# A change to a kernel

A Trainium2 kernel in raw Bass. Each change is traced through the code before it is run; then its result is given, and at the end why.

## The inputs

From the reference program:

~~~python
D_MODEL = 1024
BATCH = 1
SEQ = 256
DEPTH = 2
HEAD_DIM = 64
MOBA_HEADS = 8
SWA_HEADS = 8
SWA_KV_HEADS = 2
MOBA_WIDTH = MOBA_HEADS * HEAD_DIM
SWA_WIDTH = SWA_HEADS * HEAD_DIM
SWA_KV_WIDTH = SWA_KV_HEADS * HEAD_DIM
MIX_WIDTH = MOBA_WIDTH + SWA_WIDTH
IN_WIDTH = 3 * MOBA_WIDTH + SWA_WIDTH + 2 * SWA_KV_WIDTH
MOBA_BLOCK = 256
MOBA_TOPK = 3
MOBA_Q_CHUNK = 32
SWA_WINDOW = 128
D_FF = -(-8 * D_MODEL // (3 * 256)) * 256
ROPE_THETA = 10000.0
EPS = 1e-6
NEG_INF = -1e30
SPLIT_OFFSETS = [MOBA_WIDTH, 2 * MOBA_WIDTH, 3 * MOBA_WIDTH,
                 3 * MOBA_WIDTH + SWA_WIDTH, 3 * MOBA_WIDTH + SWA_WIDTH + SWA_KV_WIDTH]
kernel_name = "hymba_moba_swa_sink_sandwich_trunk"
_drawn_inputs = setup_inputs
def setup_inputs(seed: int = 0) -> dict:
    key = jax.random.key(seed)
    ks = jax.random.split(key, 16)
    f32 = jnp.float32
    def nrm(k, shape, scale):
        return jax.random.normal(k, shape, f32) * scale
    def gain(k, width):
        return 1.0 + 0.05 * jax.random.normal(k, (DEPTH, width), f32)
    return {
        "x": jax.random.normal(ks[0], (BATCH, SEQ, D_MODEL), f32),
        "w_in": nrm(ks[1], (DEPTH, D_MODEL, IN_WIDTH), D_MODEL ** -0.5),
        "b_in": nrm(ks[2], (DEPTH, IN_WIDTH), 0.02),
        "w_out": nrm(ks[3], (DEPTH, MIX_WIDTH, D_MODEL), MIX_WIDTH ** -0.5),
        "g_attn_pre": gain(ks[4], D_MODEL),
        "g_attn_post": gain(ks[5], D_MODEL),
        "g_moba_out": gain(ks[6], MOBA_WIDTH),
        "g_swa_out": gain(ks[7], SWA_WIDTH),
        "attn_sinks": nrm(ks[8], (DEPTH, SWA_HEADS), 0.5),
        "g_ffn_pre": gain(ks[9], D_MODEL),
        "g_ffn_post": gain(ks[10], D_MODEL),
        "w_gate": nrm(ks[11], (DEPTH, D_MODEL, D_FF), D_MODEL ** -0.5),
        "w_up": nrm(ks[12], (DEPTH, D_MODEL, D_FF), D_MODEL ** -0.5),
        "w_down": nrm(ks[13], (DEPTH, D_FF, D_MODEL), D_FF ** -0.5),
    }
def setup_inputs(seed=0):
    import zlib
    import numpy as np
    out = dict(_drawn_inputs(seed))
    spreads = {}
    factors = {'attn_sinks': 3.348}
    for name, (base, spread) in spreads.items():
        noise = np.random.default_rng([zlib.crc32(name.encode()), seed]).standard_normal(out[name].shape)
        drawn = base * np.exp(spread * noise) if base else spread * noise
        out[name] = __import__('jax').numpy.asarray(drawn.astype(out[name].dtype))
    for name, factor in factors.items():
        out[name] = (out[name] * factor).astype(out[name].dtype)
    return out
~~~

## The kernel

This version passes the check below. Parts that the changes do not touch are left out, as marked.

~~~python
from contextlib import ExitStack
import concourse.bass as bass
from concourse import mybir
F32 = mybir.dt.float32
F32R = mybir.dt.float32r
BF16 = mybir.dt.bfloat16
ACT = mybir.ActivationFunctionType
ALU = mybir.AluOpType
AX = mybir.AxisListType
P = 128
D = 1024
T = 2
SEQ = P * T
HEAD = 64
HEADS = 8
GROUP = HEADS * HEAD
KV = 2 * HEAD
IN = 4 * GROUP + 2 * KV
# ... lines 19 to 23 left out
MOBA, SWA = 0, 1
BLOCK = 2048
BLOCKS = [("in", 0, 8, 3 * GROUP + GROUP, 256)]
for col in (3 * GROUP, GROUP, 0, 2 * GROUP):
# ... lines 28 to 52 left out
PROJ_COLS = [(4 * GROUP, 256), (3 * GROUP, BANK), (GROUP, BANK), (0, BANK), (2 * GROUP, BANK)]
# ... lines 54 to 70 left out
def completes(b, t):
# ... lines 72 to 78 left out
    return [("proj", (b + 1) // 2, t)] if m == "in" else [(m, col // BANK, t)]
ROUNDS = [(0, (0, 1, 2, 3)), (1, (0, 1)), (1, (2, 3))]
class Order:
    def __init__(self, names):
        self.names = list(names)
        self.at = {n: i for i, n in enumerate(self.names)}
        self.n = len(self.names)
        self.said = 0
    def tick(self, name):
        assert self.names[self.said % self.n] == name, (self.names[self.said % self.n], name)
        self.said += 1
    def before(self, L, name):
        return L * self.n + self.at[name]
    def done(self, L, name):
        return L * self.n + self.at[name] + 1
HOLDS = [[] for _ in range(8)]
for ci in range(5):
    for t in range(T):
        if (ci, t) != (0, 1):
            HOLDS[2 - 2 * t + ci % 2].append(("proj", ci, t))
# ... lines 99 to 105 left out
        HOLDS[2 - 2 * t].append(("gate" if c < LAST else "both", c, t))
        if c < LAST:
            HOLDS[3 - 2 * t].append(("up", c, t))
for c in range(2):
    HOLDS[2 + c].append(("down", 0, c))
    HOLDS[c].append(("down", 1, c))
for j in range(2):
    HOLDS[4 + j].append(("ht", 0, j, 1))
    for g in (SWA, MOBA):
        for r in range(3 if g == SWA else 2):
# ... lines 116 to 122 stand in the diff
def trunk(nc, x_in, b_in, g_attn_pre, g_attn_post, g_moba, g_swa, sinks_in,
          g_ffn_pre, g_ffn_post, w_blocks, rope_in, first_lead_in, first_rest_in, second_in, out):
    depth = b_in.shape[0]
    with ExitStack() as ctx:
        def sb(name, shape, dt=F32):
            return ctx.enter_context(nc.sbuf_tensor(name, shape, dt))
        def sem(name):
# ... lines 130 to 136 stand in the diff
        gain_a = gains[:, 0:D]
        gain_ffn = gains[:, D:2 * D]
        bias = gain_ffn.rearrange("p (a n) -> p a n", a=2)
        gain_b = sb("gain_b", [P, D])
        work = sb("work", [P, 11, BANK])
        stage = work[:, 0, :]
        roped = {(ci, t): work[:, 1 + (T * ci + t - T) % 3, :] for ci in range(1, 4) for t in range(T)}
        probs, probsT = ({(g, r): work[:, (at - 4 if (g, r) == (MOBA, 2) else at):][:, 0:2, :]
                          for g in (SWA, MOBA) for r in range(3)} for at in (4, 6))
        o = [work[:, 8 + t, :] for t in range(T)]
# ... lines 147 to 154 left out
        xT = [[first_group[k // 2][:, (6 * t + k % 2) * P:(6 * t + k % 2 + 1) * P] for k in range(D // P)]
              for t in range(T)]
        still = work[:, 9, :].bitcast(BF16)
        silu = [work[:, 2 + t, :] for t in range(T)]
        f = [work[:, 8 + t, :] for t in range(T)]
        squares = [work[:, 6 + t, :] for t in range(T)]
        crossed = [work[:, 4 + t, :] for t in range(T)]
        with ExitStack() as mixers:
            def mixer_sb(name, shape):
                return mixers.enter_context(nc.sbuf_tensor(name, shape, F32))
# ... lines 165 to 171 stand in the diff
        ident = sb("ident", [P, P])
        masks = sb("masks", [P, 4, P], BF16)
        rope = sb("rope", [P, 2, T, HEAD // 2])
        cos, sin = rope[:, 0], rope[:, 1]
        sinks = sb("sinks", [P, 2, 4])
        neg_max = sb("neg_max", [P, 2, T, 2, 4])
        row_sum = sb("row_sum", [P, 2, T, 2, 4])
        neg_sinks = sb("neg_sinks", [P, 2, 4])
        sink_exp = sb("sink_exp", [P, 2, 4])
        norms = sb("norms", [P, 16])
# ... lines 182 to 184 left out
        constants = sb("constants", [P, 2])
        minus_half, eps = constants[:, 0:1], constants[:, 1:2]
        junk = [[squares[t].bitcast(BF16) for t in range(T)], [rope_tmp.bitcast(BF16)] * T]
        bank = [ctx.enter_context(nc.psum_tensor(f"bank{b}", [P, BANK], F32)) for b in range(8)]
# ... lines 189 to 211 left out
        full = [sem(f"full{b}") for b in range(8)]
        drained = [sem(f"drained{b}") for b in range(8)]
        hiT_ready = sem("hiT_ready")
        x_ready = sem("x_ready")
        rows_ready = sem("rows_ready")
        squares_x = sem("squares_x")
        rstd_x_ready = sem("rstd_x_ready")
        squares_y = sem("squares_y")
        rstd_y_ready = sem("rstd_y_ready")
        rotated = sem("rotated")
        max_ready = sem("max_ready")
        sink_arg_ready = sem("sink_arg_ready")
        neg_sinks_ready = sem("neg_sinks_ready")
        sink_exp_ready = sem("sink_exp_ready")
        probsT_used = sem("probsT_used")
# ... lines 227 to 232 stand in the diff
        half_ready = sem("half_ready")
        squares_ready = [sem(f"squares_ready{t}") for t in range(T)]
        crossed_in = sem("crossed_in")
        f_hi_ready = sem("f_hi_ready")
        last_silu_ready = sem("last_silu_ready")
        f_lo_ready = sem("f_lo_ready")
        s_added = sem("s_added")
        s_hi_ready = sem("s_hi_ready")
        s_lo_ready = sem("s_lo_ready")
        sums_ready = sem("sums_ready")
# ... lines 243 to 246 left out
        pool_step = sem("pool_step")
        dve_step = sem("dve_step")
        HELD = [Order(names) for names in HOLDS]
# ... lines 250 to 254 left out
        O_READY, R_O, O_SCALED = (Order(groups) for _ in range(3))
        later = [(1, 1), (2, 0), (2, 1), (3, 0), (3, 1)]
        turns = [(0, 0), (1, 0), (0, 1)] + later
        def turned(L, key):
            return len(turns) * L + turns.index(key) + 1
        rounds = [(g, r) for g in (SWA, MOBA) for r in range(3)]
        MAX = Order([(g, r, j) for g, r in rounds for j in range(2)])
        PV = Order([(g, r, j) for g, r in rounds for j in range(2) if r == 1 or j == 0])
        SINK_ARG, SINK_EXP = Order([0, 1]), Order([0, 1])
        HIT = Order([("ht", 0, 0, 0), ("ht", 0, 0, 1), ("ht", 0, 1, 0), ("ht", 0, 1, 1), ("mix", SWA, 0),
                     ("mix", SWA, 1), ("mix", MOBA, 0), ("mix", MOBA, 1), ("ht", 1, 0, 0), ("ht", 1, 0, 1),
                     ("ht", 1, 1, 0), ("ht", 1, 1, 1)])
        F_PARTS = Order([(c, t) for c in range(FFN_CHUNKS) for t in range(T)])
        def transposed(name):
# ... lines 269 to 274 stand in the diff
            return L * FFN_CHUNKS + c + 1
        def f_view(c, t):
            return crossed[t][:, 0:f_blocks(c) * P].rearrange("p (i k b) -> p k i b", i=4, b=32)
        def f_odd(c, t, u):
            return crossed[t].rearrange("p (i k u b) -> p u k i b", i=4, u=2, b=32)[:, u]
        def fast_pairs(c):
            return min(2, FAST - 2 * c)
        def f_tiles(s, c, t):
            if c == 0:
                return fT[s][:, 4 * t:4 + 2 * t, :]
            if c == 1:
                return fT[s][:, 14 + 4 * t:18 + 3 * t, :]
            if c == 2:
                return fT[s][:, 25 + 4 * t:29 + 4 * t, :]
            if c < LAST:
                return fX[s][:, 8 * (c - 3) + 4 * t:8 * (c - 3) + 4 * t + 4, :]
            return actT[s][:, 0:f_blocks(c), tokens(t)]
        def s_tiles(s, c):
            return fT[s][:, 6:14, :] if c == 0 else fT[s][:, 21:25, :]
# ... lines 294 to 308 left out
        def tokens(t):
            return slice(t * P, (t + 1) * P)
# ... lines 311 to 314 left out
        def _(sp):
# ... lines 316 to 332 left out
            def projected(L, ci, t):
                name = ("proj", ci, t)
                place_free(drained[BANK_OF[name]], HELD[BANK_OF[name]].done(L, name) + 1)
# ... lines 336 to 351 left out
            for L in range(depth):
                for b in LOADED[RAW + 1:]:
                    load_block(L, b)
                    if b == 6:
                        place_free(rows_ready, ROWS.done(L, (0, 1)))
                        sp.dma_start(gain_a[:, 0:GROUP], broadcast(g_moba[L], GROUP)).then_inc(gain_a_in, 16)
                        sp.dma_start(gain_a[:, GROUP:D], broadcast(g_swa[L], GROUP)).then_inc(gain_a_in, 16)
# ... lines 359 to 384 left out
            sp.dma_start(out[0, tokens(0), :], x[:, 0, :]).then_inc(out_done, 16)
            for c in range(2):
                sp.wait_ge(half_ready, c + 1)
                cols = slice(c * BANK, (c + 1) * BANK)
                sp.dma_start(out[0, tokens(1), cols], x[:, 1, cols]).then_inc(out_done, 16)
            sp.wait_ge(out_done, 16 * 3)
        @block.gpsimd
        def _(pool):
# ... lines 393 to 396 left out
            for t in range(T):
                for half in range(2):
                    b = BANK_OF["ht", 0, t, half]
                    HELD[b].tick(("ht", 0, t, half))
                    pool.sem_inc(full[b], 1)
                    pool.sem_inc(drained[b], 1)
                    HIT.tick(("ht", 0, t, half))
                    pool.sem_inc(hiT_ready, 1)
                ROWS.tick((0, t))
# ... lines 406 to 420 left out
            def link(L, ins):
                n_step[0] += 1
                ins.then_inc(pool_step, 1)
                pool.wait_ge(pool_step, n_step[0])
            def rms_x(L, ph, t):
# ... lines 426 to 430 left out
                R_X.tick((ph, t))
            def rms_y(L, ph, t):
# ... lines 433 to 440 left out
                else:
                    pool.wait_ge(squares_y, SQ_Y.done(L, (ph, t, 1)))
                    link(L, nc.gpsimd.tensor_tensor(ss_y[:, t, 0:1], ss_y[:, t, 0:1], ss_y[:, t, 1:2], ALU.add))
                nc.gpsimd.tensor_tensor(rstd_y[:, t:t + 1], ss_y[:, t, 0:1], minus_half, ALU.pow
                                        ).then_inc(rstd_y_ready, 1)
                R_Y.tick((ph, t))
            def rms_o(L, g, t):
                b = BANK_OF["pv", g, t]
                pool.wait_ge(drained[b], HELD[b].done(L, ("pv", g, t)) + 1)
                link(L, nc.gpsimd.tensor_tensor(ss_o[:, t:t + 1], ss_o[:, t:t + 1], eps, ALU.add))
# ... lines 451 to 456 stand in the diff
                if L or c:
                    pool.wait_ge(f_lo_ready, F_PARTS.before(L, (c, 0)))
                if 0 < c <= FAST_CHUNKS:
                    pool.wait_ge(s_added, FAST_CHUNKS * L + c)
                n = 32 * f_blocks(c)
                for i in range(4):
                    for j in range(4):
                        ins = nc.gpsimd.tensor_copy(work[32 * j:32 * j + 32, 4:6, i * n:(i + 1) * n],
                                                    work[32 * i:32 * i + 32, 6:8, j * n:(j + 1) * n])
                ins.then_inc(crossed_in, 1)
            pool.wait_ge(const_ready, 8)
            rms_x(0, 0, 0)
# ... lines 469 to 475 stand in the diff
                rms_x(L, 1, 0)
                rms_y(L, 0, 1)
                rms_x(L, 1, 1)
                for c in range(FFN_CHUNKS):
                    exchange(L, c)
                rms_y(L, 1, 0)
                if L < depth - 1:
                    rms_x(L + 1, 0, 0)
                rms_y(L, 1, 1)
                if L < depth - 1:
# ... lines 486 to 488 left out
        def _(act):
            def hi(L, b, wait=True):
# ... lines 491 to 499 left out
                elif completes(last % NB, T - 1):
                    name = completes(last, T - 1)[-1]
                    act.wait_ge(full[BANK_OF[name]], HELD[BANK_OF[name]].done(L, name))
                elif wait:
                    act.wait_ge(block_used, USED.done(L, last % NB) + (USED.n if last >= 0 else 0))
                if m == "sum":
                    nc.scalar.activation(w["h"][:, slot(L, b), :].rearrange("p (a n) -> p a n", a=2), sums_of(k0 // 2),
                                         ACT.Copy).then_inc(hi_ready, 1)
                else:
                    at = BANK if m == "raw" else 0
                    nc.scalar.activation(w["h"][:, slot(L, b), at:], raw[:, r, at:], ACT.Copy).then_inc(hi_ready, 1)
            def hi_early(b, p):
                cols = early_cols(b, p)
                act.wait_ge(group_in[p] if b == 0 else part_in.get((b, p), raw_in[b]), 16)
                nc.scalar.activation(w["h"][:, b, cols], raw[:, b, cols] if b else first_raw[p], ACT.Copy
                                     ).then_inc(hi_part.get((b, p), hi_ready), 1)
            def hiT_early(t, k0, k1):
                for k in range(k0, k1):
                    act.wait_ge(group_in[k // 2], 16)
                    nc.scalar.activation(actT["h"][:, k, tokens(t)], xT[t][k], ACT.Copy, scale=gT[:, k:k + 1]
                                         ).then_inc(hiT_first[t], 1)
            def after(L, b):
                for c in freed_by(b):
                    hi(L, c)
            def hiT(L, name):
                b = BANK_OF[name]
                dst, k, nk, t = transposed(name)
                act.wait_ge(full[b], HELD[b].done(L, name))
                nc.scalar.activation(dst["h"][:, k:k + nk, tokens(t)],
# ... lines 529 to 534 stand in the diff
                F_PARTS.tick((c, t))
            def hi_s(L, c):
                act.wait_ge(s_added, FAST_CHUNKS * L + c + 1)
                nc.scalar.activation(s_tiles("h", c), s_raw(c).rearrange("p s k n -> p (s k) n"), ACT.Copy
                                     ).then_inc(s_hi_ready, 1)
            def keep_m1(L):
                act.wait_ge(block_used, USED.done(L, FIRST_LATE - 2) + USED.n)
                nc.scalar.activation(m1_sum, products[0][:], ACT.Copy).then_inc(m1_kept, 1)
            def sum_x(L, ph, t):
                into = junk[ph][t] if (L, ph) != (0, 0) else work[:, 10 - t, :].bitcast(BF16)
                nc.scalar.activation(into, x[:, t, :], ACT.Square, scale=D ** -0.5,
                                     accum_out=ss_x[:, t:t + 1]).then_inc(squares_x, 1)
                SQ_X.tick((ph, t))
            def sum_y(L, ph, t, halves=(0, 1)):
                for c in halves:
                    name = ("down" if ph else "out", t, c)
                    b = BANK_OF[name]
                    act.wait_ge(full[b], HELD[b].done(L, name))
                    nc.scalar.activation(y[t][:, c, :], bank[b][:], ACT.Square, scale=D ** -0.5,
                                         accum_out=ss_y[:, t, c:c + 1]).then_inc(squares_y, 1)
                    SQ_Y.tick((ph, t, c))
            def keep_qk(L, ci, t):
                b = BANK_OF["qk", ci, t]
                act.wait_ge(full[b], HELD[b].done(L, ("qk", ci, t)))
                dst = (kT[SWA], qT[SWA], kT[MOBA], qT[MOBA])[ci]
                n = dst.shape[1]
                nc.scalar.activation(dst[:, :, tokens(t)], bank[b][:, 0:n * P].rearrange("p (i n) -> p i n", i=n),
                                     ACT.Copy).then_inc(drained[b], 1)
            def exps(L, g, r):
                t, pairs = ROUNDS[r]
                keys = P * (t + 1)
                for j in range(2):
                    b = BANK_OF["scores", g, r, j]
                    act.wait_ge(max_ready, MAX.done(L, (g, r, j)))
                    if (g, r) not in ((SWA, 0), (MOBA, 2)):
                        pg, pr = rounds[rounds.index((g, r)) - 1]
                        act.wait_ge(full[4 + j], HELD[4 + j].done(L, ("pt", pg, pr, j)))
# ... lines 572 to 577 left out
            def keep_probsT(L, g, r):
                for j in range(2):
                    b = BANK_OF["pt", g, r, j]
                    act.wait_ge(full[b], HELD[b].done(L, ("pt", g, r, j)))
                    if (g, r) not in ((SWA, 0), (MOBA, 2)):
# ... lines 583 to 585 left out
                        else:
                            act.wait_ge(full[7], HELD[7].done(L, ("pv", pg, ROUNDS[pr][0])))
                    nc.scalar.activation(probsT[g, r][:, j, :], bank[b][:], ACT.Copy).then_inc(drained[b], 1)
            def sink_exps(L, t):
                act.wait_ge(sink_arg_ready, SINK_ARG.done(L, t))
                nc.scalar.activation(sink_exp[:], sink_exp[:], ACT.Exp).then_inc(sink_exp_ready, 1)
                SINK_EXP.tick(t)
            def sum_o(L, g, t):
                b = BANK_OF["pv", g, t]
                act.wait_ge(o_ready, O_READY.done(L, (g, t)))
                nc.scalar.activation(bank[b][:], o[t], ACT.Square, scale=GROUP ** -0.5, accum_out=ss_o[:, t:t + 1]
                                     ).then_inc(drained[b], 1)
            def silus(L, c, t):
                n = min(BANK, FF - c * BANK)
                name = ("gate" if c < LAST else "both", c, t)
                b = BANK_OF[name]
                act.wait_ge(full[b], HELD[b].done(L, name))
                if c == 0:
                    act.wait_ge(rstd_x_ready, R_X.done(L, (1, t)))
                else:
                    bu = BANK_OF["up", c - 1, t]
                    act.wait_ge(drained[bu], HELD[bu].done(L, ("up", c - 1, t)) + 1)
# ... lines 608 to 621 left out
            act.wait_ge(full[BANK_OF["proj", 0, 0]], HELD[BANK_OF["proj", 0, 0]].done(0, ("proj", 0, 0)))
            sum_x(0, 0, 1)
            for L in range(depth):
# ... lines 625 to 630 left out
                else:
                    hiT(L, ("ht", 0, 1, 0))
                    hiT(L, ("ht", 0, 1, 1))
# ... lines 634 to 649 left out
                keep_qk(L, 2, 0)
                if L == 0:
                    after(L, 4)
                exps(L, SWA, 2)
                sink_exps(L, 1)
                keep_qk(L, 2, 1)
                keep_probsT(L, SWA, 2)
                after(L, 5)
                keep_qk(L, 3, 0)
                after(L, 6)
# ... lines 660 to 672 stand in the diff
                keep_probsT(L, MOBA, 2)
                sum_o(L, MOBA, 1)
                sum_y(L, 0, 0)
                hiT(L, ("mix", MOBA, 1))
                after(L, 9)
                act.wait_ge(x_ready, X_READY.done(L, (0, 0)))
                sum_x(L, 1, 0)
                after(L, 10)
                hiT(L, ("ht", 1, 0, 0))
                hiT(L, ("ht", 1, 0, 1))
# ... lines 683 to 688 left out
                hiT(L, ("ht", 1, 1, 0))
                hiT(L, ("ht", 1, 1, 1))
# ... lines 691 to 722 left out
                if L < depth - 1:
# ... lines 724 to 726 left out
                    hiT(L + 1, ("ht", 0, 0, 0))
                    hiT(L + 1, ("ht", 0, 0, 1))
# ... lines 729 to 736 left out
        def _(dve):
            PER_LAYER = 14 + 2 * FAST_CHUNKS + 2 * FAST + 4
            n_step = [0]
            def link(L, ins):
                n_step[0] += 1
                ins.then_inc(dve_step, 1)
                dve.wait_ge(dve_step, n_step[0])
            def lo(L, b):
                dve.wait_ge(hi_ready, L * NB + b + 1)
                m, k0 = BLOCKS[b][0:2]
                if m == "sum":
                    low, high = (w[s][:, slot(L, b), :].rearrange("p (a n) -> p a n", a=2) for s in "lh")
                    nc.vector.tensor_tensor(low, sums_of(k0 // 2), high.bitcast(F32), ALU.subtract
                                            ).then_inc(lo_ready, 1)
                else:
                    at = BANK if m == "raw" else 0
                    nc.vector.tensor_tensor(w["l"][:, slot(L, b), at:], raw[:, raw_slot(L, b), at:],
                                            w["h"][:, slot(L, b), at:].bitcast(F32), ALU.subtract).then_inc(lo_ready, 1)
# ... lines 755 to 757 left out
            def lo_early(b, p):
# ... lines 759 to 763 left out
                nc.vector.tensor_tensor(w["l"][:, b, cols], raw[:, b, cols] if b else first_raw[p], w["h"][:, b, cols].bitcast(F32),
                                        ALU.subtract).then_inc(lo_part.get((b, p), lo_ready), 1)
            def loT_early(t, k0, k1):
                for k in range(k0, k1):
                    dve.wait_ge(hiT_first[t], k + 1)
                    nc.vector.scalar_tensor_tensor(actT["l"][:, k, tokens(t)], xT[t][k], gT[:, k:k + 1],
                                                   actT["h"][:, k, tokens(t)].bitcast(F32), ALU.mult, ALU.subtract
                                                   ).then_inc(loT_first[t], 1)
            def loT(L, name):
                b = BANK_OF[name]
                dst, k, nk, t = transposed(name)
                dve.wait_ge(hiT_ready, HIT.done(L, name))
                nc.vector.tensor_tensor(dst["l"][:, k:k + nk, tokens(t)],
# ... lines 777 to 782 stand in the diff
                else:
                    dve.wait_ge(gain_ffn_in, (L + 1) * 16)
                gain = gain_ffn if ph else gain_a
                nc.vector.tensor_tensor(y[t].rearrange("p a n -> p (a n)"), x[:, t, :], gain, ALU.mult
                                        ).then_inc(rows_ready, 1)
                ROWS.tick((ph, t))
            def project(L, ci, t, turn=True):
                b = BANK_OF["proj", ci, t]
                n = PROJ_COLS[ci][1]
                if t == 0:
# ... lines 793 to 795 left out
                dve.wait_ge(full[b], HELD[b].done(L, ("proj", ci, t)))
# ... lines 797 to 809 left out
            def rotate(L, ci, t, n):
                half = HEAD // 2
                heads = n // HEAD
                b = BANK_OF["proj", ci, t]
                if (L, ci, t) == (0, 0, 0):
                    dve.wait_ge(tables_in, 16)
                if (ci, t) in ((2, 1), (3, 0), (3, 1)):
                    past = {(2, 1): (1, 0), (3, 0): (1, 1), (3, 1): (2, 0)}[ci, t]
                    held = BANK_OF[("qk", *past)]
                    dve.wait_ge(full[held], HELD[held].done(L, ("qk", *past)))
                dve.wait_ge(drained[b], HELD[b].done(L, ("proj", ci, t)) + 1)
# ... lines 821 to 823 left out
                straight, crossed = (m[:, 0:n].rearrange("p (h a d) -> p h a d", a=2, d=half)
                                     for m in (stage, rope_tmp))
                nc.vector.tensor_tensor(crossed, straight, s, ALU.mult)
                link(L, nc.vector.tensor_tensor(straight, straight, c, ALU.mult))
                straight, crossed = (m[:, 0:n].rearrange("p (j i d) -> p j i d", j=2, d=HEAD) for m in (stage, rope_tmp))
                dst = roped[ci, t][:, 0:n].rearrange("p (i j d) -> p j i d", j=2, d=HEAD)
                nc.vector.tensor_tensor(dst[:, :, :, 0:half], straight[:, :, :, 0:half], crossed[:, :, :, half:HEAD],
                                        ALU.subtract)
                nc.vector.tensor_tensor(dst[:, :, :, half:HEAD], straight[:, :, :, half:HEAD], crossed[:, :, :, 0:half],
                                        ALU.add).then_inc(rotated, 1)
            def maxima(L, g, r):
# ... lines 835 to 845 left out
                for j in range(2):
                    b = BANK_OF["scores", g, r, j]
                    dve.wait_ge(full[b], HELD[b].done(L, ("scores", g, r, j)))
                    for q, head in enumerate(pairs):
                        own = bank[b][:, q * keys:(q + 1) * keys]
                        ins = nc.vector.tensor_tensor_reduce(
                            own, own, mask, -SCALE, neg_sinks[:, j, head:head + 1] if g == SWA else -NEG,
                            ALU.add, ALU.min, neg_max[:, g, t, j, head:head + 1])
                    ins.then_inc(max_ready, 1)
                    MAX.tick((g, r, j))
                if g == SWA and r != 1:
# ... lines 857 to 859 left out
                    SINK_ARG.tick(t)
            def normalise(L, g, t):
                b = BANK_OF["pv", g, t]
                sums = row_sum[:, g, t, :, :].rearrange("p j i -> p (j i)")
                dve.wait_ge(full[b], HELD[b].done(L, ("pv", g, t)))
# ... lines 865 to 867 left out
                link(L, nc.vector.reciprocal(sums, sums))
                nc.vector.tensor_tensor(o[t].rearrange("p (h d) -> p h d", h=HEADS),
                                        bank[b][:].rearrange("p (h d) -> p h d", h=HEADS),
                                        sums.unsqueeze(2).broadcast_to([P, HEADS, HEAD]), ALU.mult
                                        ).then_inc(o_ready, 1)
                O_READY.tick((g, t))
            def scale_o(L, g, t):
                if (g, t) == (SWA, 0):
                    dve.wait_ge(gain_a_in, (L * 3 + 2) * 16)
                dve.wait_ge(rstd_o_ready, R_O.done(L, (g, t)))
# ... lines 878 to 883 stand in the diff
                    b = BANK_OF[name]
                    if (t, c) == (0, 0):
                        dve.wait_ge(gain_b_in, (L * 2 + ph + 1) * 16)
                    dve.wait_ge(squares_y, SQ_Y.done(L, (ph, t, c)))
                    if (L, ph, t, c) == (depth - 1, 1, 1, 1):
                        dve.wait_ge(last_eps_ready, 1)
                        nc.vector.tensor_tensor(ss_y[:, t, 0:1], ss_y[:, t, 0:1], ss_y[:, t, 1:2], ALU.add
                                                ).then_inc(last_sum_ready, 1)
                    nc.vector.tensor_tensor(y[t][:, c, :], bank[b][:], gain_b[:, c * BANK:(c + 1) * BANK], ALU.mult
                                            ).then_inc(drained[b], 1)
            def update_x(L, ph, t):
                b = BANK_OF["down" if ph else "out", t, 1]
                dve.wait_ge(drained[b], HELD[b].done(L, ("down" if ph else "out", t, 1)) + 1)
# ... lines 897 to 899 left out
                X_READY.tick((ph, t))
            def finish_x():
                name = ("down", 1, 1)
                b = BANK_OF[name]
                dve.wait_ge(drained[b], HELD[b].done(depth - 1, name) + 1)
# ... lines 905 to 909 left out
            def swiglu(L, c, t):
                n = min(BANK, FF - c * BANK)
                name = ("up" if c < LAST else "both", c, t)
                b = BANK_OF[name]
                dve.wait_ge(full[b], HELD[b].done(L, name))
                if c < LAST:
                    bg = BANK_OF["gate", c, t]
                    dve.wait_ge(drained[bg], HELD[bg].done(L, ("gate", c, t)) + 1)
# ... lines 918 to 924 left out
            def squares_f(L, c, t):
                name = ("up" if c < LAST else "both", c, t)
                b = BANK_OF[name]
                n = P * f_blocks(c)
                dve.wait_ge(drained[b], HELD[b].done(L, name) + 1)
                if L or c:
                    dve.wait_ge(crossed_in, f_count(L, c) - 1)
                nc.vector.transpose(squares[t][:, 0:n].rearrange("p (j k b) -> p j k b", j=4, b=32),
                                    f[t][:, 0:n].rearrange("p (k j b) -> p j k b", j=4, b=32)
                                    ).then_inc(squares_ready[t], 1)
            def lo_f(L, c, t):
                dve.wait_ge(f_hi_ready, F_PARTS.done(L, (c, t)))
                nc.vector.tensor_tensor(f_part("l", c, t), f_from(c, t), f_part("h", c, t).bitcast(F32), ALU.subtract
                                        ).then_inc(f_lo_ready, 1)
            def add_s(L, c):
# ... lines 940 to 944 left out
                nc.vector.tensor_tensor(s3, a11, a21, ALU.subtract)
                link(L, nc.vector.tensor_tensor(s1, a21, a22, ALU.add))
                link(L, nc.vector.tensor_tensor(s2, s1, a11, ALU.subtract))
                nc.vector.tensor_tensor(s4, a12, s2, ALU.subtract).then_inc(s_added, 1)
            def lo_s(L, c):
                dve.wait_ge(s_hi_ready, FAST_CHUNKS * L + c + 1)
                nc.vector.tensor_tensor(s_tiles("l", c), s_raw(c).rearrange("p s k n -> p (s k) n"),
                                        s_tiles("h", c).bitcast(F32), ALU.subtract).then_inc(s_lo_ready, 1)
            def add_squares(L, n):
# ... lines 954 to 958 left out
                link(L, nc.vector.tensor_tensor(dst[:, 0, :].rearrange("p (a n) -> p a n", a=2),
                                                raw[:, r, BANK:3 * BANK].rearrange("p (a n) -> p a n", a=2),
                                                b12.unsqueeze(1).broadcast_to([P, 2, BANK]), ALU.subtract))
                link(L, nc.vector.tensor_tensor(dst[:, 1, 0:BANK], dst[:, 0, BANK:2 * BANK], b11, ALU.add))
                nc.vector.tensor_tensor(dst[:, 1, BANK:2 * BANK], b21, dst[:, 1, 0:BANK], ALU.subtract
                                        ).then_inc(sums_ready, 1)
            def join(L, t, c, what):
                x = bank[BANK_OF["down", t, c]]
                nc.vector.tensor_tensor(x[:], x[:], what, ALU.add).then_inc(joined, 1)
            def join_first(L):
# ... lines 969 to 974 left out
                link(L, nc.vector.tensor_tensor(u4, u2, m5[:], ALU.subtract))
                join(L, 0, 1, u4)
            def join_second(L):
# ... lines 978 to 982 left out
                link(L, nc.vector.tensor_tensor(u7, u3, m5[:], ALU.subtract))
# ... lines 984 to 994 left out
            for L in range(depth):
# ... lines 996 to 1008 left out
                else:
# ... lines 1010 to 1012 left out
                    loT(L, ("ht", 0, 1, 0))
                    loT(L, ("ht", 0, 1, 1))
# ... lines 1015 to 1020 left out
                    project(L, 2, 0)
                    after(L, 2)
                    normalise(L, SWA, 0)
                    maxima(L, SWA, 1)
                project(L, 2, 1)
                if L:
                    after(L, 3)
                    project(L, 3, 0)
                    maxima(L, SWA, 2)
                else:
                    maxima(L, SWA, 2)
# ... lines 1032 to 1037 stand in the diff
                maxima(L, MOBA, 0)
                normalise(L, SWA, 1)
# ... lines 1040 to 1052 stand in the diff
                normalise(L, MOBA, 1)
                scale_o(L, MOBA, 1)
                scale_y(L, 0, 0)
                update_x(L, 0, 0)
                loT(L, ("mix", MOBA, 1))
                dve.wait_ge(x_ready, X_READY.done(L, (0, 0)))
                scale_rows(L, 1, 0)
                after(L, 9)
                loT(L, ("ht", 1, 0, 0))
                loT(L, ("ht", 1, 0, 1))
# ... lines 1063 to 1069 left out
                loT(L, ("ht", 1, 1, 0))
                loT(L, ("ht", 1, 1, 1))
# ... lines 1072 to 1126 left out
                if L < depth - 1:
# ... lines 1128 to 1130 left out
                    loT(L + 1, ("ht", 0, 0, 0))
                    loT(L + 1, ("ht", 0, 0, 1))
# ... lines 1133 to 1143 left out
        def _(pe):
            def claim(L, name):
                b = BANK_OF[name]
                HELD[b].tick(name)
                pe.wait_ge(drained[b], HELD[b].before(L, name) + 1)
                return bank[b]
            def landed(L, name):
                b = BANK_OF[name]
                pe.wait_ge(drained[b], HELD[b].done(L, name) + 1)
            def multiply(L, t, b, halves=(0, 1), asks=None, apart=False, late=False):
# ... lines 1154 to 1156 left out
                if m == "in":
                    names = [("proj", (b + 1) // 2, t)]
# ... lines 1159 to 1170 left out
                if m == "down":
                    at = k0 % 4 - (1 if (k0 // 4, t) == (1, 1) else 0)
                    left = {s: f_tiles(s, k0 // 4, t)[:, at:at + nk, :] for s in "hl"}
                else:
                    left = {s: actT[s][:, k0:k0 + nk, tokens(t)] for s in "hl"}
                n = min(n, BANK)
                right = {s: w[s][:, slot(L, b), :].rearrange("p (k n) -> p k n", k=nk) for s in "hl"}
# ... lines 1178 to 1184 left out
                for at, (k, s, r, name) in enumerate(steps):
# ... lines 1186 to 1190 left out
                    ins = nc.tensor.matmul(bank[BANK_OF[name]][:, 0:n], left[s][:, k, :],
# ... lines 1192 to 1195 left out
                    if name in final and k == nk - 1 and (s, r) == tail:
                        ins.then_inc(full[BANK_OF[name]], 1)
                if t == T - 1 and halves[-1] == 1 and not final:
                    ins.then_inc(block_used, 1)
                    USED.tick(b)
                return ins
            def product(out_, left, right, first, last):
                for s, r in (("h", "h"), ("h", "l"), ("l", "h")):
                    ins = nc.tensor.matmul(out_[:], left[s], right[r], start=first and (s, r) == ("h", "h"),
                                           stop=last and (s, r) == ("l", "h"))
                return ins
            def squares(L, n):
# ... lines 1208 to 1211 left out
                x11, x12, x21 = (bank[BANK_OF["down", t, q]] for t, q in ((0, 0), (0, 1), (1, 0)))
                a11, a12 = ({s: f_tiles(s, c, 0)[:, 2 * k + u, :] for s in "hl"} for u in range(2))
                a22 = {s: f_tiles(s, c, 1)[:, k, :] for s in "hl"}
                s1, s3, s2, s4 = ({s: s_tiles(s, c)[:, fast_pairs(c) * q + k, :] for s in "hl"} for q in range(4))
                b11, b22, b21 = ({s: w[s][:, slot(L, b), q * BANK:(q + 1) * BANK] for s in "hl"} for q in range(1, 4))
                t1, t3, t2, t4 = ({s: w[s][:, slot(L, b + 1), q * BANK:(q + 1) * BANK] for s in "hl"} for q in range(4))
# ... lines 1218 to 1223 left out
                USED.tick(b)
# ... lines 1225 to 1227 left out
                if last:
                    for ins in ends:
                        ins.then_inc(products_full, 1)
                product(x21, a22, t4, False, last).then_inc(block_used, 1)
                USED.tick(b + 1)
            def early(b, t, p, *products, last=False):
                name = ("proj", b, t)
                nk, n = BLOCKS[b][2], BLOCKS[b][4]
                right = {s: w[s][:, b, :].rearrange("p (k n) -> p k n", k=nk) for s in "hl"}
                for s, r in products:
# ... lines 1238 to 1241 left out
                    for k in range(*EARLY[b][p]):
# ... lines 1243 to 1246 left out
                        ins = nc.tensor.matmul(bank[BANK_OF[name]][:, 0:n], actT[s][:, k, tokens(t)], right[r][:, k, :],
                                               start=first,
                                               stop=last and (s, r) == products[-1] and k == nk - 1)
                return ins
# ... lines 1251 to 1254 left out
            def transpose(L, name, src, n):
                out_ = claim(L, name)
                for q in range(n):
                    ins = nc.tensor.transpose(out_[:, q * P:(q + 1) * P], src(q), ident[:])
                ins.then_inc(full[BANK_OF[name]], 1)
# ... lines 1260 to 1263 left out
            def qk(L, ci, t):
                pe.wait_ge(rotated, turned(L, (ci, t)))
                transpose(L, ("qk", ci, t), lambda q: roped[ci, t][:, q * P:(q + 1) * P], 1 if ci == 0 else 4)
            def scores(L, g, r):
                t, pairs = ROUNDS[r]
                keys = P * (t + 1)
                last_q, last_k = (("qk", 1, t), ("qk", 0, t)) if g == SWA else (("qk", 3, t), ("qk", 2, t))
                for name in (last_q, last_k):
                    landed(L, name)
                for j in range(2):
                    claim(L, ("scores", g, r, j))
                for n, i in enumerate(pairs):
                    for j in range(2):
                        side = slice(j * HEAD, (j + 1) * HEAD)
                        last = n == len(pairs) - 1
                        b = BANK_OF["scores", g, r, j]
                        ins = nc.tensor.matmul(bank[b][:, n * keys:(n + 1) * keys], qT[g][side, i, tokens(t)],
                                               kT[g][side, i if g == MOBA else 0, 0:keys], start=n == 0, stop=last)
                        if last:
                            ins.then_inc(full[b], 1)
            def probs_transposed(L, g, r, j):
                landed(L, ("scores", g, r, j))
                transpose(L, ("pt", g, r, j), lambda q: probs[g, r][:, j, q * P:(q + 1) * P], 4)
            def values(L, g, r, j):
# ... lines 1288 to 1290 left out
                landed(L, ("pt", g, r, j))
                b = BANK_OF["pv", g, t]
                blocks = t + 1
                if j == 0:
                    ci = 0 if g == SWA else 4
                    landed(L, ("proj", ci, t))
                for n, i in enumerate(pairs):
                    h = 4 * j + i
                    cols = slice(h * HEAD, (h + 1) * HEAD) if g == MOBA else slice(j * HEAD, (j + 1) * HEAD)
                    for kb in range(blocks):
                        at = (n * blocks + kb) * P
                        for side in range(4):
                            rows = slice(side * 32, (side + 1) * 32)
                            ins = nc.tensor.matmul(bank[b][rows, h * HEAD:(h + 1) * HEAD],
# ... lines 1305 to 1307 left out
                if j == 1 and r != 1:
                    ins.then_inc(full[b], 1)
                else:
                    ins.then_inc(probsT_used, 1)
                    PV.tick((g, r, j))
            def mix(L, g, t):
                pe.wait_ge(o_scaled, O_SCALED.done(L, (g, t)))
                transpose(L, ("mix", g, t), lambda q: o[t][:, q * P:(q + 1) * P], 4)
            def f_landed(L, c, t):
                pe.wait_ge(f_lo_ready, F_PARTS.done(L, (c, t)))
            def rows_landed(L, ph, t):
                for half in range(2):
                    landed(L, ("ht", ph, t, half))
            hh, hl, lh = ("h", "h"), ("h", "l"), ("l", "h")
            warm(8)
            for p in range(4):
                for t in range(T):
                    ins = early(0, t, p, hh, lh, hl, last=p == 3)
                    if p == 3:
                        ins.then_inc(full[BANK_OF["proj", 0, t]], 1)
            early(1, 0, 0, hh, lh)
            early(1, 1, 0, hh, lh)
            early(1, 0, 0, hl)
            early(1, 1, 0, hl)
            early(1, 0, 1, hh, lh)
            early(1, 1, 1, hh, lh)
            early(1, 0, 1, hl)
            early(1, 1, 1, hl).then_inc(block_used, 1)
            USED.tick(1)
            pe.wait_ge(const_ready, 8)
            for L in range(depth):
                if L == 0:
# ... lines 1340 to 1342 left out
                    qk(L, 0, 0)
                    multiply(L, 1, 3, (0,))
                    qk(L, 1, 0)
                    multiply(L, 1, 3, (1,))
                    scores(L, SWA, 0)
                    qk(L, 0, 1)
                else:
# ... lines 1350 to 1355 left out
                    qk(L, 0, 0)
                    rows_landed(L, 0, 1)
                    multiply(L, 1, 0)
                    qk(L, 1, 0)
# ... lines 1360 to 1363 left out
                    qk(L, 0, 1)
# ... lines 1365 to 1368 left out
                if L:
                    qk(L, 1, 1)
                multiply(L, 1, 4, (1,))
                if L == 0:
                    qk(L, 1, 1)
# ... lines 1374 to 1381 left out
                qk(L, 2, 0)
# ... lines 1383 to 1388 left out
                qk(L, 2, 1)
                multiply(L, 1, 6, (0,))
                probs_transposed(L, SWA, 2, 0)
                multiply(L, 1, 6, (1,))
                probs_transposed(L, SWA, 2, 1)
                multiply(L, 0, 7)
                qk(L, 3, 0)
                multiply(L, 0, 8, (0,))
                values(L, SWA, 2, 0)
                values(L, SWA, 2, 1)
# ... lines 1399 to 1407 stand in the diff
                values(L, MOBA, 0, 0)
# ... lines 1409 to 1418 stand in the diff
                mix(L, MOBA, 0)
                probs_transposed(L, MOBA, 2, 0)
                probs_transposed(L, MOBA, 2, 1)
                multiply(L, 0, 10, (1,))
                values(L, MOBA, 1, 0)
                values(L, MOBA, 1, 1)
                values(L, MOBA, 2, 0)
                values(L, MOBA, 2, 1)
# ... lines 1427 to 1433 stand in the diff
                multiply(L, 1, 10)
                landed(L, ("mix", MOBA, 1))
                multiply(L, 1, 11, (0,))
                rows(L, 1, 0)
                multiply(L, 1, 11, (1,))
                multiply(L, 1, 12)
                rows_landed(L, 1, 0)
                b = FIRST_FFN
                multiply(L, 0, b)
                multiply(L, 0, b + 1)
# ... lines 1444 to 1457 left out
                for b in range(FIRST_DOWN, FIRST_LATE):
                    if b in RAW_AT:
                        squares(L, RAW_AT.index(b))
# ... lines 1461 to 1479 left out
def kernel(**inputs):
# ... lines 1481 to 1492 left out
    for b, at in enumerate(LOADED):
# ... lines 1494 to 1508 left out
    args = [nc.dram_tensor("in_" + n, a.shape, mybir.dt.from_np(a.dtype), kind="ExternalInput").ap()
            for n, a in arrays.items()]
    args.append(nc.dram_tensor("out", (1, SEQ, D), F32, kind="ExternalOutput").ap())
# ... lines 1512 to 1514 left out
~~~

## The check

Each version is built for the chip and then run in the instruction-level simulator with its race detector on. The run must end, and the outputs must be finite and agree with the reference within bounds. A version can fail by a data race, a semaphore race, a deadlock, NaN or inf, wrong values, a read of memory that it has not written, or a refusal by the build. The simulator fills memory that was never written with NaN and refuses most reads of bytes that still belong to an earlier tile.

## Change 1, to the kernel above

~~~diff
--- before.py
+++ after.py
@@ -116,7 +116,7 @@
             HOLDS[4 + j] += [("scores", g, r, j), ("pt", g, r, j)]
     HOLDS[4 + j].append(("ht", 1, j, 1))
 HOLDS[6] += [("ht", 0, 0, 0), ("qk", 0, 0), ("qk", 1, 0), ("qk", 0, 1), ("qk", 1, 1), ("qk", 2, 0), ("qk", 2, 1),
-             ("qk", 3, 0), ("qk", 3, 1), ("mix", SWA, 0), ("mix", SWA, 1), ("mix", MOBA, 0), ("mix", MOBA, 1),
+             ("qk", 3, 0), ("qk", 3, 1), ("mix", MOBA, 0), ("mix", MOBA, 1),
              ("ht", 1, 0, 0)]
 HOLDS[7] += [("ht", 0, 1, 0), ("proj", 0, 1), ("pv", SWA, 0), ("pv", SWA, 1), ("pv", MOBA, 0), ("pv", MOBA, 1), ("ht", 1, 1, 0)]
 BANK_OF = {name: b for b in range(8) for name in HOLDS[b]}
@@ -130,7 +130,6 @@
             return ctx.enter_context(nc.semaphore(name))
         x = sb("x", [P, T, D])
         actT = {s: sb("actT_" + s, [P, D // P, SEQ], F32R) for s in "hl"}
-        fT = {s: sb("fT_" + s, [P, 33, P], F32R) for s in "hl"}
         raw = sb("raw", [P, RAW, BLOCK])
         w = {s: sb("w_" + s, [P, SLOTS, BLOCK], F32R) for s in "hl"}
         gains = sb("gains", [P, 2 * D])
@@ -165,7 +164,10 @@
             v = {MOBA: mixer_sb("v_moba", [P, T, GROUP]), SWA: mixer_sb("v_swa", [P, T, KV])}
             qT = {g: mixer_sb(f"qT_{g}", [P, 4, SEQ]) for g in (MOBA, SWA)}
             kT = {MOBA: mixer_sb("kT_0", [P, 4, SEQ]), SWA: mixer_sb("kT_1", [P, 1, SEQ])}
+            mixed_squares, mixed_crossed = ([mixer_sb(f"mixed_{kind}{t}", [P, GROUP]) for t in range(T)]
+                                            for kind in ("squares", "crossed"))
         fX = {s: sb("fX_" + s, [P, 18, P], F32R) for s in "hl"}
+        fT = {s: sb("fT_" + s, [P, 33, P], F32R) for s in "hl"}
         sums = [gains[:].rearrange("p (a n) -> p a n", a=2), work_row[:, 0:4 * BANK].rearrange("p (a n) -> p a n", a=2)]
         m1_sum = rope_tmp
         u4, u2, u3, u7 = (work[:, q, :] for q in (0, 2, 3, 2))
@@ -227,6 +229,9 @@
         o_ready = sem("o_ready")
         rstd_o_ready = sem("rstd_o_ready")
         o_scaled = sem("o_scaled")
+        mixed_squares_ready = sem("mixed_squares_ready")
+        mixed_crossed_in = sem("mixed_crossed_in")
+        mixed_lo_ready = sem("mixed_lo_ready")
         eps_added = sem("eps_added")
         last_eps_ready = sem("last_eps_ready")
         last_sum_ready = sem("last_sum_ready")
@@ -269,6 +274,10 @@
             if name[0] == "ht":
                 return actT, 4 * name[3], 4, name[2]
             return actT, 4 * name[1], 4, name[2]
+        def mixed_view(t):
+            return mixed_crossed[t].rearrange("p (i k b) -> p k i b", i=4, b=32)
+        def mixed_part(s, t):
+            return actT[s][:, 4:8, tokens(t)].rearrange("p k (i b) -> p k i b", b=32)
         def f_blocks(c):
             return min(4, KF - 4 * c)
         def f_count(L, c):
@@ -451,6 +460,14 @@
                 nc.gpsimd.tensor_tensor(rstd_o[:, t:t + 1], ss_o[:, t:t + 1], minus_half, ALU.pow
                                         ).then_inc(rstd_o_ready, 1)
                 R_O.tick((g, t))
+            def carry_mixed(L, t):
+                pool.wait_ge(mixed_squares_ready, T * L + t + 1)
+                for i in range(4):
+                    for j in range(4):
+                        ins = nc.gpsimd.tensor_copy(mixed_crossed[t][32 * j:32 * j + 32, i * P:(i + 1) * P],
+                                                    mixed_squares[t][32 * i:32 * i + 32, j * P:(j + 1) * P])
+                ins.then_inc(mixed_crossed_in, 1)
+                pool.wait_ge(mixed_crossed_in, T * L + t + 1)
             def exchange(L, c):
                 for t in range(T):
                     pool.wait_ge(squares_ready[t], f_count(L, c))
@@ -469,7 +486,9 @@
             rms_x(0, 0, 1)
             for L in range(depth):
                 rms_o(L, SWA, 0)
+                carry_mixed(L, 0)
                 rms_o(L, SWA, 1)
+                carry_mixed(L, 1)
                 rms_o(L, MOBA, 0)
                 rms_o(L, MOBA, 1)
                 rms_y(L, 0, 0)
@@ -529,6 +548,12 @@
                                      bank[b][:, 0:nk * P].rearrange("p (k n) -> p k n", k=nk), ACT.Copy
                                      ).then_inc(hiT_ready, 1)
                 HIT.tick(name)
+            def hi_mixed(L, t):
+                act.wait_ge(mixed_crossed_in, T * L + t + 1)
+                b = BANK_OF["proj", 4, t]
+                act.wait_ge(full[b], HELD[b].done(L, ("proj", 4, t)))
+                nc.scalar.activation(mixed_part("h", t), mixed_view(t), ACT.Copy).then_inc(hiT_ready, 1)
+                HIT.tick(("mix", SWA, t))
             def hi_f(L, c, t):
                 act.wait_ge(crossed_in, f_count(L, c))
                 nc.scalar.activation(f_part("h", c, t), f_from(c, t), ACT.Copy).then_inc(f_hi_ready, 1)
@@ -660,13 +685,13 @@
                 keep_qk(L, 3, 1)
                 exps(L, MOBA, 0)
                 sum_o(L, SWA, 1)
-                hiT(L, ("mix", SWA, 0))
+                hi_mixed(L, 0)
                 keep_probsT(L, MOBA, 0)
                 after(L, 7)
                 after(L, 8)
                 sum_o(L, MOBA, 0)
                 exps(L, MOBA, 1)
-                hiT(L, ("mix", SWA, 1))
+                hi_mixed(L, 1)
                 exps(L, MOBA, 2)
                 keep_probsT(L, MOBA, 1)
                 hiT(L, ("mix", MOBA, 0))
@@ -777,6 +802,10 @@
                                         bank[b][:, 0:nk * P].rearrange("p (k n) -> p k n", k=nk),
                                         dst["h"][:, k:k + nk, tokens(t)].bitcast(F32), ALU.subtract
                                         ).then_inc(drained[b], 1)
+            def lo_mixed(L, t):
+                dve.wait_ge(hiT_ready, HIT.done(L, ("mix", SWA, t)))
+                nc.vector.tensor_tensor(mixed_part("l", t), mixed_view(t), mixed_part("h", t).bitcast(F32), ALU.subtract
+                                        ).then_inc(mixed_lo_ready, 1)
             def scale_rows(L, ph, t):
                 if ph == 0:
                     dve.wait_ge(gain_a_in, L * 3 * 16)
@@ -878,6 +907,11 @@
                 nc.vector.scalar_tensor_tensor(o[t], o[t], rstd_o[:, t:t + 1], gain_a[:, g * GROUP:(g + 1) * GROUP],
                                                ALU.mult, ALU.mult).then_inc(o_scaled, 1)
                 O_SCALED.tick((g, t))
+            def squares_mixed(L, t):
+                dve.wait_ge(o_scaled, O_SCALED.done(L, (SWA, t)))
+                nc.vector.transpose(mixed_squares[t].rearrange("p (j k b) -> p j k b", j=4, b=32),
+                                    o[t].rearrange("p (k j b) -> p j k b", j=4, b=32)
+                                    ).then_inc(mixed_squares_ready, 1)
             def scale_y(L, ph, t):
                 for c in range(2):
                     name = ("down" if ph else "out", t, c)
@@ -1032,6 +1066,7 @@
                     after(L, 3)
                     project(L, 3, 0)
                 scale_o(L, SWA, 0)
+                squares_mixed(L, 0)
                 after(L, 4)
                 project(L, 3, 1)
                 after(L, 5)
@@ -1040,13 +1075,14 @@
                 project(L, 4, 0)
                 after(L, 6)
                 scale_o(L, SWA, 1)
-                loT(L, ("mix", SWA, 0))
+                squares_mixed(L, 1)
+                lo_mixed(L, 0)
                 project(L, 4, 1)
                 normalise(L, MOBA, 0)
                 maxima(L, MOBA, 1)
                 maxima(L, MOBA, 2)
                 scale_o(L, MOBA, 0)
-                loT(L, ("mix", SWA, 1))
+                lo_mixed(L, 1)
                 after(L, 7)
                 after(L, 8)
                 loT(L, ("mix", MOBA, 0))
@@ -1399,9 +1435,7 @@
                 scores(L, MOBA, 0)
                 qk(L, 3, 1)
                 multiply(L, 0, 8, (1,))
-                multiply(L, 1, 7, (0,))
-                mix(L, SWA, 0)
-                multiply(L, 1, 7, (1,))
+                multiply(L, 1, 7)
                 probs_transposed(L, MOBA, 0, 0)
                 probs_transposed(L, MOBA, 0, 1)
                 multiply(L, 1, 8)
@@ -1409,10 +1443,8 @@
                 values(L, MOBA, 0, 1)
                 scores(L, MOBA, 1)
                 scores(L, MOBA, 2)
-                landed(L, ("mix", SWA, 0))
-                multiply(L, 0, 9, (0,))
-                mix(L, SWA, 1)
-                multiply(L, 0, 9, (1,))
+                pe.wait_ge(mixed_lo_ready, T * L + 1)
+                multiply(L, 0, 9)
                 probs_transposed(L, MOBA, 1, 0)
                 probs_transposed(L, MOBA, 1, 1)
                 multiply(L, 0, 10, (0,))
@@ -1427,7 +1459,7 @@
                 landed(L, ("mix", MOBA, 0))
                 multiply(L, 0, 11)
                 multiply(L, 0, 12)
-                landed(L, ("mix", SWA, 1))
+                pe.wait_ge(mixed_lo_ready, T * L + 2)
                 multiply(L, 1, 9, (0,))
                 mix(L, MOBA, 1)
                 multiply(L, 1, 9, (1,))
~~~

### Trace

1. Inventory, in diff order.
- `HOLDS[6]` loses `("mix", SWA, 0)` and `("mix", SWA, 1)`.
- `fT` is allocated after `fX`, once `mixers` has closed. Four `[P, GROUP]` fp32 buffers join `mixers`.
- There are three new semaphores, and the views `mixed_view` and `mixed_part`.
- Pool: `carry_mixed`, after each SWA `rms_o`.
- ACT: `hi_mixed` replaces two `hiT` calls.
- DVE: `lo_mixed` replaces two `loT` calls; `squares_mixed` follows each SWA `scale_o`.
- PE: both SWA `mix` calls go, the split multiplies are joined, and two `landed` calls become `mixed_lo_ready` waits.

2. Space. `mixers` held v 4096+1024, qT 8192 and kT 4096+1024, which is 18432 bytes per partition. With 4*2048 more it is 26624. `fX` takes 2*18*512 = 18432 and `fT` takes 2*33*512 = 33792, together 52224. The old peak of the three was 33792+18432 = 52224. The new one is max(26624, 52224), so the footprint does not grow. `fX` again lies over v/qT/kT exactly. `fT_h` starts at offset 18432: tiles 0-3 lie on `mixed_squares0`, 4-7 on `mixed_squares1`, 8-11 on `mixed_crossed0`, 12-15 on `mixed_crossed1`. `fT_l` starts at 35328, clear of them.

3. Is the layout right? DVE transposes 32x32 blocks only, as the Trainium skill says in "VectorE: DVE Perf Modes". Take `o[32i+a, 128k+32j+b]`. After `squares_mixed` it sits in partition 32i+b, column (j,k,a). Pool copies `[32i.., j*P..]` to `[32j.., i*P..]`, giving partition 32j+b, column (i,k,a). For i=0,j=0 that is columns 0:128 unchanged; for i=1,j=2, partitions 32:64 columns 256:384 go to partitions 64:96 columns 128:256; for i=3,j=3, partitions 96:128 columns 384:512 stay. `mixed_view` reads "p (i k b) -> p k i b", so token = 32i+b and feature = 128k+partition. `mixed_part` writes actT k 4..7, the same place as `4 * name[1]` with SWA=1. Values agree.

4. Operands. All four buffers are SBUF fp32. The transpose has the form of `squares_f`, and the Pool copies have 32-partition starts and touch no PSUM. `mixed_crossed[t].rearrange` acts on the object that `sb` allocation returned, whereas `gains[:].rearrange` slices first. Whether the returned object takes it is not shown; this remains a small build question.

5. Counts on bank 6. PE now ticks qk(3,1), then mix MOBA 0, mix MOBA 1, ht(1,0,0), matching the list. `claim` for mix MOBA 0 waits for the drain by `keep_qk(L, 3, 1)`. HIT still names `("mix", SWA, t)`, and `hi_mixed` ticks at the old positions with one `hiT_ready` increment each. Lines hidden elsewhere could name the removed keys; nothing printed does.

6. Does `hi_mixed` overwrite actT while PE reads projection operands? The removed `full[6]` wait ordered this. Now `act.wait_ge(full[b], HELD[b].done(L, ("proj", 4, t)))` stands there. Blocks 7 and 8 both map to proj 4, and full comes from the closing matmul of that t. All reads of tokens t precede it on PE, and the tensor engine page states that matmuls complete in program order. `lo_mixed` waits on `hiT_ready`, so its write of the low half inherits this.

7. Data chain. DVE self-waits `o_scaled` before `squares_mixed`, which closes the same-engine read-after-write. Pool waits `mixed_squares_ready` at 2L+t+1: 1, 2 in layer 0; 3, 4 in layer 1. The increment rides on the sixteenth copy. The GPSIMD page warns that cores are not a barrier to each other, but each core takes its shares in order, the sixteen destinations are disjoint, and completion needs all eight cores. ACT waits `mixed_crossed_in` at the same counts. PE waits `mixed_lo_ready` 2L+1 before block 9 of t=0 and 2L+2 before block 9 of t=1, so blocks 9 and 10 have both halves.

8. Reuse of `o[t]`. The PE reader is gone; the reader is now the DVE transpose. `normalise(L, MOBA, 0)` follows `lo_mixed(L, 0)`, whose wait reaches back through ACT and Pool to `mixed_squares_ready`. `normalise(L, MOBA, 1)` follows `lo_mixed(L, 1)` likewise. Both overwrites are ordered by completion.

9. The new overlap, within a layer. ACT `hi_f(L,0,0)` writes tiles 0:4 and `hi_f(L,0,1)` tiles 4:6, over `mixed_squares`. Pool's reads finished before `mixed_crossed_in` 2L+2, which ACT has waited for. `hi_s(L,0)` writes 6:14 and `hi_f(L,1,0)` 14:18, over `mixed_crossed`. Its DVE reader is `lo_mixed`; PE waits for `mixed_lo_ready` 2L+2, multiplies, and ACT then waits on full of the out and gate banks. ACT's own reads finished before `hiT_ready`, which DVE waited for before `mixed_lo_ready`.

10. The overlap across layers. `squares_mixed(1,0)` overwrites `fT_h` tiles 0-3, which layer 0's down matmuls read. DVE has by then waited for full of layer 1 projections, issued by PE after every down multiply. ACT's writes there were seen through `f_hi_ready` and `s_hi_ready`. Pool's write into tiles 8-15 follows DVE through `mixed_squares_ready`.

11. Is there a cycle? Pool: rms_o(SWA,0), carry 0, rms_o(SWA,1), carry 1. Carry 0 needs only DVE after scale_o(SWA,0). rms_o(SWA,1) needs `sum_o(L, SWA, 1)`, which ACT issues before `hi_mixed(L, 0)`. DVE puts `squares_mixed(L, 1)` before `lo_mixed(L, 0)`. The wait for full proj(4,0) needs PE only up to `multiply(L, 0, 8, (1,))`, which `project(L, 4, 0)` on DVE already needs. `hi_mixed(L, 1)` needs `multiply(L, 1, 8)`, before which PE wants probs transposed for MOBA 0, from `exps(L, MOBA, 0)` earlier on ACT. No wait turns back.

12. Removed waits. `keep_probsT(L, MOBA, 0)` and `exps(L, MOBA, 1)` have explicit full waits. `exps(L, MOBA, 2)` writes work 0:2, formerly `stage` and roped(2,1): `max_ready` covers DVE, and `keep_qk(L, 2, 1)` covers the PE read. `rstd_o` and `ss_o` reuse passes through `o_ready` after the SWA `scale_o`. Each new semaphore has a single incrementing engine.

13. Weighing. No ordering, count or value fault appears. The riskiest access is `fT_h` over the mixed buffers, closed within a layer by `pe.wait_ge(mixed_lo_ready, T * L + 2)` and across layers by the projection full waits. What remains is hidden lines and the unsliced `rearrange`. The forecast is a pass.

Verdict before the run: it passes the check (chance of passing: 83 in 100).

### Result

The version passed the check. It also gave the right result on a Trainium2 chip.

## Why change 1 passed

A near version failed with a data race:

~~~text
RaceCondition: Serialization hazard (Pool instruction with Q7 core 0 reading SBUF partitions 32-47 then Pool instruction with Q7 core 2 reading SBUF partitions 32-47): the earlier instruction is Pool instruction #27 and engine Pool is only synchronized with Pool instructions through #19 when the current instruction issues; two Q7 cores both reading, or both writing, the same 16 SBUF partitions at the same time can corrupt data and hang the Pool engine (seen on trn2 hardware). Make the Pool engine wait for the earlier instruction's completion before it issues the current one.
Earlier instruction:
[cut]
~~~

From that version to this one:

~~~diff
--- before.py
+++ after.py
@@ -468,4 +468,5 @@
                                                     mixed_squares[t][32 * i:32 * i + 32, j * P:(j + 1) * P])
                 ins.then_inc(mixed_crossed_in, 1)
+                pool.wait_ge(mixed_crossed_in, T * L + t + 1)
             def exchange(L, c):
                 for t in range(T):
~~~

The change holds because `carry_mixed` ends with `pool.wait_ge(mixed_crossed_in, T * L + t + 1)` on Pool itself, the only line the near version lacks.

The copies read `mixed_squares[t][32 * i:32 * i + 32, ...]`. With cores counted from the operand's start partition, `i = 1` makes core 0 read partitions 32-47. The next Pool work, `rms_o(L, SWA, 1)`, adds over all 128 partitions of `ss_o` from start 0, so core 2 reads 32-47. Its wait on `drained` is met by `sum_o(L, SWA, 1)`, which ACT issues before `hi_mixed(L, 0)` and which therefore proves nothing about the copies.

The near run reports this hazard: core 0 in #27, then core 2, with Pool synchronized only through #19. The pair is likely an `i = 1` copy and that add; the message names neither. The same gap would follow `carry_mixed(L, 1)`, since `sum_o(L, MOBA, 0)` precedes `hi_mixed(L, 1)` (not run separately).

Inside `carry_mixed` each copy spans 32 partitions from a multiple of 32, so every 16-partition group stays with one core. Before it, `mixed_squares_ready` reaches back through DVE to `rstd_o_ready`.

The deciding rule, that two cores must not both read the same 16 partitions at once, comes from the message. The GPSIMD page adds that consecutive Pool instructions are no barrier between cores.

The trace in hindsight. The forecast was right, but the reasons miss the riskiest place. Step 7 cites the core warning and clears the sixteen copies among themselves, yet never names Pool's own wait after them or compares them with the following `rms_o`. Step 11 records that `sum_o(L, SWA, 1)` precedes `hi_mixed(L, 0)`, the fact that makes that wait necessary, and uses it only against deadlock. Step 13 picks the `fT_h` overlap as the riskiest access instead.

Step 9 is loose in one place: it sets `hi_s(L,0)`'s tiles 6:14 over `mixed_crossed`, but by step 2's own offsets tiles 6 and 7 lie on `mixed_squares1`, whose Pool reads ACT has already waited for. The layout, byte totals and semaphore counts recount correctly. Steps 4 and 5 left doubts about the unsliced `rearrange` and about hidden uses of the removed keys; the result settles both, since the kernel builds and runs.

To carry over. When Pool copies starting at partition 32, 64 or 96 are added beside full-height Pool instructions, map each operand's 16-partition groups to cores from its start partition, and find the completion wait or explicit drain that separates any two instructions in which different cores both read, or both write, one group. A semaphore raised by another engine before it has seen those copies does not supply that wait.
